# A change to a kernel

A Trainium2 kernel in raw Bass. Each change is traced through the code before it is run; then its result is given, and at the end why.

## The inputs

From the reference program:

~~~python
D_MODEL = 1024
BATCH = 1
SEQ = 512
DEPTH = 1
EPS = 1e-6
A_GROUPS = 8
A_GROUP_DIM = D_MODEL // A_GROUPS
A_WIDTH = A_GROUPS * A_GROUP_DIM
CHUNK = 128
B_HEADS = 8
B_HEAD_DIM = D_MODEL // 16
B_V_DIM = 2 * B_HEAD_DIM
QK_WIDTH = B_HEADS * 2 * B_HEAD_DIM
B_WIDTH = B_HEADS * B_V_DIM
Q_BLOCK = 128
IN_COLS = 2 * A_WIDTH + 2 * QK_WIDTH + B_WIDTH
N_GROUPS = 4
EXPERTS_PER_GROUP = 8
N_EXPERTS = N_GROUPS * EXPERTS_PER_GROUP
TOP_K = 2
D_EXPERT = D_MODEL // 4
MOE_BLOCK = 128
MEM_LEN = 256
HEAD_DIM = 64
NSA_HEADS = 8
NSA_GROUPS = 2
NSA_HPG = NSA_HEADS // NSA_GROUPS
NSA_WIDTH = NSA_HEADS * HEAD_DIM
KV_WIDTH = NSA_GROUPS * HEAD_DIM
CMP_BLOCK = 32
CMP_STRIDE = 16
CMP_HIDDEN = 256
SLC_BLOCK = 64
SLC_TOPK = 16
WINDOW = 512
NSA_Q_BLOCK = 64
FORCE = 1e6
CONV_WIDTH = 512
CONV_KSIZE = 31
MEM_HEADS = 4
MEM_HEAD_DIM = 128
MEM_WIDTH = MEM_HEADS * MEM_HEAD_DIM
N_BRANCH = 3
D_FF = -(-8 * D_MODEL // (3 * 256)) * 256
RMS_EPS = 1e-6
LN_EPS = 1e-5
def setup_inputs(seed=0):
    out = dict(first_inputs(seed))
    for name, value in second_inputs(seed + 1).items():
        if name != "x":
            out[name + "_2"] = value
    return out
def setup_inputs(seed=0):
    import zlib
    import numpy as np
    out = dict(_drawn_inputs(seed))
    spreads = {}
    factors = {'v_norm_g': 3.743,
     'b_s': 2.961,
     'q_norm_g': 4.238,
     'k_norm_g': 2.86,
     'lambda_k1': 5.195,
     'lambda_q2': 5.584,
     'sub_norm_g': 3.944,
     'b_gate': 3.786,
     'b_rg': 5.837,
     'b_re': 4.757,
     'norm_mix_2': 8.0,
     'nsa_qk_norm_2': 8.0,
     'cmp_pos_2': 46.296,
     'conv_b_2': 47.61,
     'conv_ln_g_2': 40.009,
     'conv_ln_b_2': 198.599,
     'norm_mem_2': 8.0,
     'mem_qk_norm_2': 8.0,
     'norm_ffn_2': 14.405}
    for name, (base, spread) in spreads.items():
        noise = np.random.default_rng([zlib.crc32(name.encode()), seed]).standard_normal(out[name].shape)
        drawn = base * np.exp(spread * noise) if base else spread * noise
        out[name] = __import__('jax').numpy.asarray(drawn.astype(out[name].dtype))
    for name, factor in factors.items():
        out[name] = (out[name] * factor).astype(out[name].dtype)
    return out
~~~

## The kernel

This version passes the check below. Parts that the changes do not touch are left out, as marked.

~~~python
from contextlib import ExitStack
import numpy as np
import concourse.bass as bass
from concourse import mybir
ALU = mybir.AluOpType
ACT = mybir.ActivationFunctionType
F32 = mybir.dt.float32
AX = mybir.AxisListType.X
P = 128
D = 1024
T = 512
KD = D // P
NT = T // P
HEADS1 = 8
# ... lines 15 to 28 left out
CH = 1024
R = 6
RS = 4
R32 = mybir.dt.float32r
CPE = 3 * FE
PAIRS = EPG // 2
# ... lines 35 to 41 stand in the diff
NCHUNK = 0
for _name, _n in COUNTS:
    C0[_name] = NCHUNK
# ... lines 45 to 47 left out
def split_no(c):
    return c if c < MOE0 else c - (MOE1 - MOE0) - (CMP1 - CMP0 if c >= CMP1 else 0)
# ... lines 50 to 65 left out
def score_items(kind):
# ... lines 67 to 71 left out
        maps = ("s", "w", "c")
    else:
# ... lines 74 to 80 stand in the diff
        def sem(name):
            return ctx.enter_context(nc.semaphore(name))
        psum = ctx.enter_context(nc.psum_tensor("psum", [P, 8, 512], F32))
        area_at = -(-nc.sbuf_base // 32) * 32
        area = sb("area", [P, 60, 512])
        area_r = [nc.alloc_sbuf_tensor_at(f"area_r{i}", [P, 2, 512], R32, offset=area_at + 4096 * i) for i in range(30)]
        def tr(i):
            return area_r[i // 2][:, i % 2, :]
# ... lines 89 to 98 left out
        ident = sb("ident", [P, P])
# ... lines 100 to 103 left out
        root = sb("root", [P, 2, 512])
        eps = sb("eps", [P, 2])
        pick = sb("pick", [P, 15])
# ... lines 107 to 109 left out
        den = sb("den", [P, 16])
# ... lines 111 to 122 left out
        weights_used = sem("weights_used")
        w_hi, w_lo = sem("w_hi"), sem("w_lo")
        x_in, params_in, mem_in = sem("x_in"), sem("params_in"), sem("mem_in")
        consts = sem("consts")
        dve_self = sem("dve_self")
        def tile(i, n=512):
            return area[:, i, 0:n]
        def flat(i, n):
            return area[:, i:i + -(-n // 512), :].rearrange("p a b -> p (a b)")[:, 0:n]
# ... lines 132 to 145 stand in the diff
        tok_hi = rounded("tok_hi", 16, [P, NT, D])
        tok_lo = rounded("tok_lo", 24, [P, NT, D])
# ... lines 148 to 155 left out
        before = row[:, 256:384]
# ... lines 157 to 164 left out
        for name in ("d", "n", "m"):
            for part in ("s", "nm", "e", "p", "t", "pt", "o", "ov"):
                st[name + part] = sem(f"att{name}_{part}")
# ... lines 168 to 174 stand in the diff
                     "sp_T", "sp_hT", "sp_yh", "sp_yl", "sp_s", "sp_x", "vm_out",
                     "vsw_out", "gn_mm", "gn_act", "kv_raw", "kv_x2", "kv_xp", "cmp_gelu", "cmp_mm", "cmp_out", "cmp_root",
                     "conv_sig", "conv_out", "conv_pool", "on_rec", "on_bc", "on_norm", "ya_split", "conv_u", "ln_sum", "ln_d", "ln_sq", "ln_root", "ln_n", "ln_out",
# ... lines 178 to 200 left out
        def rhs_of(pair):
            if pair is None:
                return lambda k: (mem_part(MEMH, k), mem_part(MEML, k))
            return lambda k: (tr(pair[0] + k), tr(pair[1] + k))
# ... lines 205 to 216 left out
        def att_value(kind, h, m, b):
            if kind == "diff":
                return flat(VB, NT * D).rearrange("p (t n) -> p t n", t=NT)[:, b, P * h:P * h + P]
            if kind == "nsa":
                g = h // 4
                if m == "c":
                    return vc[0:NCMP, g, :]
                return vsw[:, b, (0 if m == "s" else 128) + 64 * g:(0 if m == "s" else 128) + 64 * g + 64]
            return tile(VM + b)[:, P * h:P * h + P]
        TURNED = {"diff": (1,), "nsa": ("s", "w", "c"), "mem": (0,)}
        PRE = {"diff": "d", "nsa": "n", "mem": "m"}
# ... lines 228 to 233 stand in the diff
            for k in range(KD):
                sp.dma_start(tile(X0 + k), xT[k]).then_inc(x_in, 16)
            def load(c, slot):
                sp.dma_start(ring[:, slot, :], stream[bass.ds(c, 1)].rearrange("a p n -> p (a n)")).then_inc(
                    loads[slot], 16)
            def segment(lo, hi, freed, less):
                turns = (hi - lo) // R
                with sp.Fori(0, turns) as t:
                    for s in range(R):
                        sp.wait_ge(freed, t * R + (lo + s - less))
# ... lines 244 to 255 left out
        def _(pool):
            steps = [0]
            def link(ins):
                steps[0] += 1
                ins.then_inc(consts, 1)
                pool.wait_ge(consts, steps[0])
# ... lines 262 to 292 left out
            def split(lo, hi):
                turns = (hi - lo) // 12
                with pool.Fori(0, turns) as t:
                    for j in range(12):
                        low(t * 12 + (split_no(lo) + j + 1), lo + j)
                for c in range(lo + 12 * turns, hi):
                    low(split_no(c) + 1, c)
            def low(count, c):
                pool.wait_ge(w_hi, count)
                nc.gpsimd.tensor_tensor(ring_lo[:, c % RS, :], ring[:, c % R, :], ring_hi[:, c % RS, :].bitcast(F32),
                                        ALU.subtract).then_inc(w_lo, 1)
            split(0, C0["vb"] + RS)
# ... lines 305 to 321 stand in the diff
                           allow_small_or_imprecise_dtypes=True).then_inc(S("consts2"), 1)
            pool.wait_ge(S("consts2"), 1)
# ... lines 324 to 329 left out
            with pool.If(crowded == 1):
                pool.wait_ge(S("ct_out"), 1)
                pool.dma_start(cT_dram, ct[:, :]).then_inc(S("ct_dram_ok"), 16)
# ... lines 333 to 355 left out
        def _(pe):
            def wait_chunk(c):
                pe.wait_ge(w_lo, split_no(c) + 1)
            def mm(out, lhsT, rhs, first, last):
                return nc.tensor.matmul(out, lhsT, rhs, start=first, stop=last)
            def mm3(out, lhsT, rhs, first, last):
                mm(out, lhsT[0], rhs[0], first, False)
                mm(out, lhsT[0], rhs[1], False, False)
                return mm(out, lhsT[1], rhs[0], False, last)
            def parts(c, lo, hi):
                return ring_hi[:, c % RS, lo:hi], ring_lo[:, c % RS, lo:hi]
            def by_tile(c, bank, rhs, n=T, off=0, nk=KD, used=True):
                wait_chunk(c)
                for k in range(nk):
                    ins = mm3(psum[:, bank, 0:n], parts(c, off + P * k, off + P * k + P), rhs(k), k == 0, k == nk - 1)
                if used:
                    ins.then_inc(weights_used, 1)
                return ins
# ... lines 374 to 378 left out
            def token_major(c, banks, lhs, nt, ready):
                for kp in range(4):
# ... lines 381 to 388 left out
                    ins.then_inc(weights_used, 1)
            def normed(name, entries, lag=2, prior=None):
                n_e = len(entries)
                for j in range(n_e + lag):
# ... lines 393 to 399 left out
                    if j >= lag:
# ... lines 401 to 403 left out
                        if jj >= 2:
                            pe.wait_ge(S(name + "root"), jj - 1)
# ... lines 406 to 412 stand in the diff
                    if u < len(units):
                        h, i = units[u]
                        for mi, m in enumerate(maps):
# ... lines 416 to 420 left out
                            ins = mm(psum[:, t % 4, 0:n], q, k, True, not masked and kind != "diff")
                            if masked:
                                ins = mm(psum[:, t % 4, n - P:n], slopes[:, 0, :], diagbig[:], False, True)
# ... lines 424 to 429 stand in the diff
                            r = (u - 2) * nt + ri
                            t = (u - 2) * nm + maps.index(m)
                            n = att_map(kind, h, i, m)[2]
                            pe.wait_ge(S(a + "p"), r + 1)
                            if r >= 2:
                                pe.wait_ge(S(a + "pt"), r - 1)
# ... lines 436 to 448 stand in the diff
                                 for b in range(-(-att_map(kind, h, i, m)[2] // P))]
# ... lines 450 to 456 stand in the diff
                def of(k):
                    if do:
                        pe.wait_ge(ready, base + k + 1)
                    return tr(hi + k), tr(lo + k)
                return of
# ... lines 462 to 473 left out
            va = flat(VA, NT * D).rearrange("p (t n) -> p t n", t=NT)
# ... lines 475 to 482 left out
            for hf in range(2):
                if hf:
                    pe.wait_ge(S("z_out"), 8)
                token_major(C0["vb"] + 4 * hf, 4 * hf, tokens(HH1, HL1), NT, lambda k: None)
            pe.wait_ge(S("vb_out"), 4)
# ... lines 488 to 519 stand in the diff
            for t in range(NT):
                for k in range(KD):
                    ins = mm(psum[:, 6, 36 * t:36 * t + 36], tile(HF + k)[:, P * t:P * t + P], wr[:, k, :],
                             k == 0, k == KD - 1)
            ins.then_inc(S("lg_mm"), 1)
            pe.wait_ge(S("rt_out"), 1)
# ... lines 526 to 533 left out
            def gathered():
                for b in range(2 * NT):
                    i, half = divmod(b, 2)
# ... lines 537 to 679 left out
            wg = sml[:, S0["wg"][0]:S0["wg"][1]].rearrange("p (k n) -> p k n", k=KD)
# ... lines 681 to 751 left out
            for m in range(KD):
                for j in range(6):
# ... lines 754 to 762 left out
                    elif j == 3:
                        by_tile(c + 3, n % 8, rhs_of((ONH, ONL)), nk=4, used=False).then_inc(S("g2_on"), 1)
                    elif j == 4:
                        by_tile(c + 3, n % 8, rhs_of((CVH, CVL)), off=512, nk=4)
                    else:
                        by_tile(c + 4, n % 8, rhs_of((OMH, OML)), nk=4)
# ... lines 769 to 775 stand in the diff
                    pe.wait_ge(S("xf_out"), KD)
                for f in range(FH):
                    if f >= 4:
                        pe.wait_ge(S("ff_out"), FH * half + f - 3)
                    for w in range(2):
                        by_tile(C0[f"ffn{half}"] + 2 * f + w, 2 * (f % 4) + w,
                                waited(FFH, FFL, S("normout"), KD * NB["nf"], f == 0 and w == 0 and half == 0))
                for f in range(FH):
                    c = C0[f"down{half}"] + f
                    wait_chunk(c)
                    for m in (6, 7, 0, 1, 2, 3, 4, 5):
                        if f == 0:
                            pe.wait_ge(S("ff_out"), FH * half + (FH - 3 if m >= 6 else FH - 2 + m // 2))
# ... lines 789 to 792 left out
                    if f < FH - 1:
                        ins.then_inc(weights_used, 1)
# ... lines 795 to 798 left out
        def _(act):
            def A(out, in_, f, bias=0.0, scale=1.0, accum=None):
                if accum is not None:
                    return nc.scalar.activation(out, in_, f, bias=bias, scale=scale, accum_out=accum)
                return nc.scalar.activation(out, in_, f, bias=bias, scale=scale)
# ... lines 804 to 807 left out
            def follow(n):
                for q in range(used[0] + 1, n + 1):
                    act.wait_ge(weights_used, q)
                    c = q - 1 + RS
                    if c < MOE0 or MOE1 <= c < CMP0 or CMP1 <= c < NCHUNK:
                        high(c)
                used[0] = max(used[0], n)
            def norm(name, src, sq, n=T, ready=None, bank=7, then=None):
                for k in range(KD):
                    if ready is not None:
                        ready(k)
                    A(sq(k), src(k), ACT.Square).then_inc(S("normsq"), 1)
# ... lines 820 to 822 left out
                A(root[:, 0, 0:n], psum[:, bank, 0:n], ACT.Sqrt, bias=eps[:, 0:1], scale=1.0 / D).then_inc(
                    S("normroot"), 1)
            def normed(name, entries, lag=1):
                for j in range(len(entries) + lag):
                    if j < len(entries):
# ... lines 828 to 831 left out
                        A(tile((SCR if name == "qk" else SCR2) + j % 2, n), psum[:, j % 4, 0:n], ACT.Square).then_inc(S(name + "sq"), 1)
                    if j >= lag:
                        jj = j - lag
                        n, inv = entries[jj][2], entries[jj][6]
                        act.wait_ge(S(name + "sum"), jj + 1)
                        if jj >= 2:
# ... lines 838 to 859 stand in the diff
                                ins = A(p, psum[:, t % 4, 0:n], ACT.Exp, negm[:, t % 16:t % 16 + 1], 1.0,
                                        den[:, t % 16:t % 16 + 1])
                            ins.then_inc(S(a + "e"), 1)
                    if 2 <= u < len(units) + 2:
                        h, i = units[u - 2]
                        for ri, m in enumerate(TURNED[kind]):
                            r = (u - 2) * nt + ri
                            n = att_map(kind, h, i, m)[2]
                            w, nb = min(n, P), -(-n // P)
                            act.wait_ge(S(a + "t"), r + 1)
                            if r >= 4:
                                act.wait_ge(S(a + "o"), (r - 4) // nt + 1)
                            A(area[0:w, PTS[kind] + r % 4, 0:P * nb], psum[0:w, 4 + r % 2, 0:P * nb], ACT.Copy).then_inc(
                                S(a + "pt"), 1)
                    if u >= 3 and (u - 3) % per == per - 1:
                        grp = (u - 3) // per
# ... lines 876 to 882 stand in the diff
            norm("n1", lambda k: tile(X0 + k), lambda k: tile(SCR + k),
                 ready=lambda k: act.wait_ge(x_in, 16 * KD) if k == 0 else None,
                 then=lambda: [high(c) for c in range(RS)])
            for hf in range(2):
                follow(C0["va"] + 4 * hf + 4)
                for t in range(NT):
                    if hf:
                        act.wait_ge(S("va_ss"), t + 1)
                    A(tile(SCR + t), psum[:, 4 * hf + t, :], ACT.Square).then_inc(S("va_sq"), 1)
# ... lines 892 to 894 left out
            for j in range(8):
                follow(C0["u"] + j + 1)
                A(tile(U + j), psum[:, j % 4, :], ACT.Copy).then_inc(S("u_out"), 1)
            vb = flat(VB, NT * D).rearrange("p (t n) -> p t n", t=NT)
            for hf in range(2):
                follow(C0["vb"] + 4 * hf + 4)
                for t in range(NT):
                    A(vb[:, t, 512 * hf:512 * hf + 512], psum[:, 4 * hf + t, :], ACT.Copy).then_inc(S("vb_out"), 1)
# ... lines 903 to 930 stand in the diff
            norm("n2", lambda k: tile(X + k), lambda k: tile(HF + k), ready=after_out1)
            act.wait_ge(S("rt_max"), 1)
            A(rt[:, 1, :, 0:GROUPS], rt[:, 1, :, 0:GROUPS], ACT.Exp).then_inc(S("rt_exp"), 1)
            act.wait_ge(S("rt_max"), 2)
            A(rs[:, 5, :], rs[:, 4, :], ACT.Exp).then_inc(S("rt_exp"), 1)
            def gathered():
                for b in range(2 * NT):
                    i, half = divmod(b, 2)
                    act.wait_ge(S("ht_mm"), b + 1)
                    A(tok_hi[:, i, 512 * half:512 * half + 512], psum[:, b, :], ACT.Copy).then_inc(S("ht_hi"), 1)
                with act.Fori(0, GROUPS) as g:
                    for p in range(PAIRS):
                        act.wait_ge(S("sp_t"), g * PAIRS + (p + 1))
                        A(selT[:, p, :], psum[:, p, :], ACT.Copy).then_inc(S("sp_selT"), 1)
                    for m in range(0, KD, 2):
                        act.wait_ge(S("sp_g"), g * KD + (m + 1))
                        A(tile(HG + m), psum[:, 4 + m % 4, :], ACT.Copy).then_inc(S("sp_ga"), 1)
                    def silu(p):
                        for ex in range(2):
                            half = slice(64 * ex, 64 * ex + 64)
                            act.wait_ge(weights_used, g * CPG + (C0["moe"] + GC["h", p] + 4 * ex + 4))
# ... lines 952 to 1070 left out
        def _(dve):
# ... lines 1072 to 1076 left out
            def link(ins):
                mark(ins)
                dve.wait_ge(dve_self, steps[0])
            def split(hi, lo, raw):
                link(V.tensor_copy(hi, raw))
                return V.tensor_tensor(lo, raw, hi.bitcast(F32), ALU.subtract)
# ... lines 1083 to 1113 left out
            def attention(kind, between=None):
                units, maps = score_items(kind)
                a, nm, nt = PRE[kind], len(maps), len(TURNED[kind])
                for u in range(len(units) + 1):
                    if u < len(units):
                        h, i = units[u]
# ... lines 1120 to 1126 stand in the diff
                                dve.wait_ge(S("nt"), t - 7)
                            if m == "c":
                                link(V.tensor_tensor(p, s, cmpneg[:, i, :], ALU.add))
                                src = p
                            else:
                                src = s
                            V.tensor_reduce(neg, src, AX, ALU.max, negate=True).then_inc(S(a + "nm"), 1)
                    if u >= 1:
                        h, i = units[u - 1]
# ... lines 1136 to 1142 stand in the diff
                                link(V.tensor_reduce(d, p, AX, ALU.add))
                                link(V.tensor_scalar(d, d, 0.5, None, ALU.max))
                            link(V.reciprocal(d, d))
                            if kind == "diff" and m == 0:
# ... lines 1147 to 1153 stand in the diff
                                V.tensor_scalar(p, p, d, gn[:, i, col:col + 1], ALU.mult, ALU.mult).then_inc(
                                    S(a + "p"), 1)
                            else:
                                V.tensor_scalar(p, p, d, None, ALU.mult).then_inc(S(a + "p"), 1)
                    if between is not None:
                        between(u)
# ... lines 1160 to 1163 left out
            V.tensor_scalar(kgs[:, 0:1], par("kg"), 0.125, None, ALU.mult).then_inc(S("lam_ok"), 1)
            V.tensor_scalar(kgs[:, 1:2], par("nsag"), 0.125, None, ALU.mult).then_inc(S("lam_ok"), 1)
            V.tensor_scalar(kgs[:, 2:3], par("memg"), float(P) ** -0.5, None, ALU.mult).then_inc(S("lam_ok"), 1)
            V.tensor_scalar(kgs[:, 3:4], par("subg"), 1.0 - LAM_INIT, None, ALU.mult).then_inc(S("lam_ok"), 1)
            lam = row[:, ROWS["lam"][0]:ROWS["lam"][1]].rearrange("p (a b n) -> p a b n", a=2, b=2)
            link(V.tensor_tensor(lamp[:], lam[:, :, 0, :], lam[:, :, 1, :], ALU.mult))
            V.tensor_reduce(lamt[:, 0:2], lamp[:], AX, ALU.add).then_inc(S("lam_e"), 1)
            dve.wait_ge(S("lam_ok"), 4)
            dve.wait_ge(consts, 21)
            va = flat(VA, NT * D).rearrange("p (t n) -> p t n", t=NT)
            for hf in range(2):
# ... lines 1175 to 1180 left out
                for t in range(NT):
                    V.tensor_tensor(va[:, t, 512 * hf:512 * hf + 512].rearrange("p (g n) -> p g n", g=4),
                                    psum[:, 4 * hf + t, :].rearrange("p (g n) -> p g n", g=4),
                                    vss[:, 4 * hf + t, :].unsqueeze(2).to_broadcast([P, 4, P]),
                                    ALU.mult).then_inc(S("va_out"), 1)
            for g in range(8):
# ... lines 1187 to 1189 left out
                V.scalar_tensor_tensor(out=z, in0=psum[:, 4 + g % 4, :].rearrange("p (c n) -> p c n", c=NT),
                                       scalar=par("gv", g), in1=bs, op0=ALU.mult, op1=ALU.add).then_inc(S("z_out"), 1)
# ... lines 1192 to 1194 left out
            normed("qk", qk_entries(), lambda j, to: tile(to))
            dve.wait_ge(S("lam_e"), 2)
            link(V.tensor_tensor(lamt[:, 5:6], lamt[:, 3:4], lamt[:, 2:3], ALU.subtract))
            link(V.tensor_scalar(lamt[:, 4:5], lamt[:, 5:6], -LAM_INIT, None, ALU.add))
# ... lines 1199 to 1221 stand in the diff
                V.tensor_tensor(tile(X + m), psum[:, m % 4, :], tile(X + m), ALU.add).then_inc(S("x1_out"), 1)
            norm("n2", lambda k: tile(X + k), lambda k: tile(HF + k), None, None, "norm2")
# ... lines 1224 to 1233 left out
            dve.wait_ge(S("lg_mm"), 1)
# ... lines 1235 to 1237 left out
            V.tensor_tensor(GX[:, :, 0:GROUPS], gl, bc(rs[:, 0, :], GROUPS), ALU.subtract).then_inc(S("rt_max"), 1)
# ... lines 1239 to 1253 left out
            V.tensor_tensor(rs[:, 4, :], rs[:, 2, :], rs[:, 1, :], ALU.subtract).then_inc(S("rt_max"), 1)
            V.tensor_tensor(EQ[:, :, 0:EXPERTS], h1, h2, ALU.add).then_inc(S("rt_out"), 1)
# ... lines 1256 to 1264 left out
            V.tensor_tensor(CB[:, :, 0:EXPERTS], h1, h2, ALU.add).then_inc(S("rt_out"), 1)
# ... lines 1266 to 1273 left out
            def gathered():
                for b in range(2 * NT):
                    i, half = divmod(b, 2)
# ... lines 1277 to 1291 left out
                with dve.Fori(0, GROUPS) as g:
# ... lines 1293 to 1299 left out
                    def hidden(p):
                        for ex in range(2):
                            half = slice(64 * ex, 64 * ex + 64)
# ... lines 1303 to 1307 left out
                    def turned(p):
                        dve.wait_ge(S("sp_T"), g * PAIRS + (p + 1))
                        src = psum[:, 2 * (p % 2), 0:256].rearrange("p (f n) -> p f n", f=FE)
                        for ex in range(2):
                            half = slice(64 * ex, 64 * ex + 64)
                            V.tensor_copy(hT[ex][:, :, half], src[:, :, half]).then_inc(S("sp_hT"), 1)
                    def low(p):
                        dve.wait_ge(S("sp_yh"), g * PAIRS + (p + 1))
                        V.tensor_tensor(yt_lo[:, p, :].rearrange("p (a b) -> p a b", a=2),
                                        psum[:, 4 + 2 * (p % 2):6 + 2 * (p % 2), :],
                                        yt_hi[:, p, :].bitcast(F32).rearrange("p (a b) -> p a b", a=2),
                                        ALU.subtract).then_inc(S("sp_yl"), 1)
# ... lines 1320 to 1335 left out
                V.tensor_copy(ct[:, :], psum[0:EXPERTS, 6, :]).then_inc(S("ct_out"), 1)
# ... lines 1337 to 1400 left out
            attention("nsa", between=lambda u: conv_taps(30 + u, min(31 + u, 2 * TAPS)))
# ... lines 1402 to 1411 left out
            for c in range(CONVT):
                V.tensor_tensor(tile(CV + c), tile(CV + c), root[:, 0, :], ALU.mult).then_inc(S("ln_n"), 1)
            dve.wait_ge(S("mov"), 4)
            for c in range(CONVT):
                split(tr(OMH + c), tr(OML + c), tile(OM + c)).then_inc(S("br_split"), 1)
            for c in range(CONVT):
                dve.wait_ge(S("ln_out"), c + 1)
                split(tr(CVH + c), tr(CVL + c), tile(CV + c)).then_inc(S("br_split"), 1)
            for m in range(KD):
                g = [tile(GATE2 + (3 * m + j) % 6) for j in range(3)]
                for j in range(3):
# ... lines 1423 to 1425 left out
                    else:
                        dve.wait_ge(weights_used, C0["merge2"] + 5 * m + 3 + j)
                    V.tensor_tensor(g[j], g[j], psum[:, (6 * m + 3 + j) % 8, :], ALU.mult).then_inc(S("g2_out"), 1)
                dve.wait_ge(S("g2_out"), 3 * m + 2)
                link(V.tensor_tensor(g[0], g[0], g[1], ALU.add))
                dve.wait_ge(S("g2_out"), 3 * m + 3)
# ... lines 1432 to 1438 stand in the diff
                V.tensor_tensor(tile(X3 + m), psum[:, m % 4, :], tile(X3 + m), ALU.add).then_inc(S("x3_out"), 1)
            norm("nf", lambda k: tile(X3 + k), lambda k: tile(SCR2 + k), lambda k: tr(FFH + k), lambda k: tr(FFL + k),
                 "normffn")
            for half in range(2):
                for f in range(FH):
                    dve.wait_ge(S("ff_silu"), FH * half + f + 1)
                    dve.wait_ge(weights_used, C0[f"ffn{half}"] + 2 * f + 2)
                    link(V.tensor_tensor(tile(RAW + f % 4), tile(SIL + f % 4), psum[:, 2 * (f % 4) + 1, :], ALU.mult))
                    split(tr(AH + f), tr(AL + f), tile(RAW + f % 4)).then_inc(S("ff_out"), 1)
                for n, m in enumerate((6, 7, 0, 1, 2, 3, 4, 5)):
                    dve.wait_ge(S("fin"), KD * half + n + 1)
                    V.tensor_tensor(tile(X3 + m), psum[:, m, :], tile(X3 + m), ALU.add).then_inc(S("xf_out"), 1)
def tiles_by_m(w):
    k, m = w.shape
    return w.reshape(k // P, P, m // P, P).transpose(2, 1, 0, 3).reshape(m // P, P, k)
# ... lines 1454 to 1458 left out
def layout(a):
    g = lambda n: np.asarray(a[n])[0]
    w_in, w2in = g("w_in"), g("w_in_2")
    wg, ua, ub = tiles_by_m(g("w_gate")), tiles_by_m(g("w_up_a")), tiles_by_m(g("w_up_b"))
# ... lines 1463 to 1469 left out
    no = tiles_by_m(g("w_nsa_out_2").reshape(8, 64, D)[order].reshape(512, D))
    co, mo = tiles_by_m(g("w_conv_out_2")), tiles_by_m(g("w_mem_out_2"))
# ... lines 1472 to 1478 stand in the diff
    parts.append(np.concatenate([(h13 if k == "h" else w2p)[:, p] for k, p in SEQ], 1).reshape(-1, P, CH))
    mkv = g("w_mem_kv_2")
# ... lines 1481 to 1491 left out
    stream = np.concatenate(parts, 0)
    two = lambda v: np.concatenate([v, v])[:, None]
    small = np.concatenate([
# ... lines 1495 to 1504 left out
    rows = np.concatenate([g("b_s").reshape(-1), g("b_rg"), g("b_re"), g("lambda_q1"), g("lambda_k1"),
# ... lines 1506 to 1508 left out
def kernel(**inputs):
# ... lines 1510 to 1512 left out
    arrays = {k: np.ascontiguousarray(v) for k, v in layout(inputs).items()}
    args = [nc.dram_tensor(k, v.shape, F32, kind="ExternalInput").ap() for k, v in arrays.items()]
# ... lines 1515 to 1520 stand in the diff
~~~

## The check

Each version is built for the chip and then run in the instruction-level simulator with its race detector on. The run must end, and the outputs must be finite and agree with the reference within bounds. A version can fail by a data race, a semaphore race, a deadlock, NaN or inf, wrong values, a read of memory that it has not written, or a refusal by the build. The simulator fills memory that was never written with NaN and refuses most reads of bytes that still belong to an earlier tile.

## Change 1, to the kernel above

~~~diff
--- before.py
+++ after.py
@@ -35,7 +35,7 @@
 SLOTS = 64
 CPG = EPG * CPE
 SEQ = [("h", 0), ("h", 1), ("w", 0), ("h", 2), ("w", 1), ("h", 3), ("w", 2), ("w", 3)]
-COUNTS = [("va", 8), ("u", 8), ("vb", 8), ("qk", 16), ("merge1", 4 * KD), ("out1", KD),
+COUNTS = [("va", 8), ("u", 8), ("vb", 8), ("qk", 16), ("gate1", 2 * KD), ("merge1", 2 * KD), ("out1", KD),
           ("moe", EXPERTS * CPE), ("vsw", 2), ("kv2", 4), ("conv", 8), ("cmp", 8), ("q2", 8),
           ("km", 4), ("vm", 4), ("merge2", 5 * KD), ("out2", KD), ("ffn0", FT), ("down0", FH), ("ffn1", FT), ("down1", FH)]
 C0 = {}
@@ -74,7 +74,7 @@
         units = [(h, i) for h in range(4) for i in range(NT)]
         maps = (0,)
     return units, maps
-def block_program(nc, xT, memT, stream, small, rows, outT, cT_dram, x_dram):
+def block_program(nc, xT, memT, stream, small, rows, outT, cT_dram, x_dram, gates_dram):
     with ExitStack() as ctx:
         def sb(name, shape):
             return ctx.enter_context(nc.sbuf_tensor(name, shape, F32))
@@ -132,14 +132,16 @@
         def par(name, i=0, n=1):
             return sml[:, S0[name][0] + i:S0[name][0] + i + n]
         X0, HH1, HL1, U, K, VB, Q, SCR, PT = 40, 0, 8, 16, 24, 32, 40, 48, 56
-        YAH, YAL, YBH, YBL = 48, 16, 24, 32
-        GATE1, MERGED1, MGH, MGL = 40, [44, 45, 46, 47, 56, 57, 58, 59], 24, 32
+        YAH, YAL, YBH, YBL = K, U, VB, Q
+        STAGE1, GA1, GB1, MGH, MGL = 54, 0, 8, 24, 8
+        ONSQ = [48, 49, 50, 51, 52, 53, 56, 57]
         X = 0
         VA = K
         HF, HG, CBT = 48, 8, 16
         HH, HL, Q2, QM, KSW, KM, VM, VSW, UP, CV, ON, OM = 8, 16, 24, 28, 32, 34, 36, 38, 40, 4, 0, 40
         SCR2, PT2, KVC, X2, XP, MEMT, MEMH, MEML = 45, 53, 57, 55, 0, 49, 53, 0
         ONH, ONL, CVH, CVL, OMH, OML, GATE2 = 24, 28, 32, 36, 45, 49, 53
+        MGH2, MGL2 = 24, 32
         X3, FFH, FFL, AH, AL, SIL, RAW = 8, 16, 0, 24, 35, 46, 50
         def rounded(name, first, shape):
             return nc.alloc_sbuf_tensor_at(name, shape, R32, offset=area_at + 2048 * first)
@@ -168,7 +170,7 @@
         S = lambda name: st[name]
         NB = {"n1": 0, "n2": 1, "nx": 2, "nm": 3, "nf": 4}
         for name in ("va_sq", "va_ss", "va_root", "va_out", "u_out", "z_mm", "z_out", "vb_out", "lam_e", "lam_ok",
-                     "g1_act", "g1_out", "x1_out", "lg_mm", "rt_max", "rt_exp", "rt_out", "ctt", "ct_out",
+                     "g1_raw", "g1_kept", "g1_in", "g1_act", "g1_out", "x1_out", "lg_mm", "rt_max", "rt_exp", "rt_out", "ctt", "ct_out",
                      "ct_dram_ok", "cb_in", "fb_silu", "fb_c", "fb_hid", "fb_y", "fb_add", "mrg1", "mrg2",
                      "pos_mm", "consts2", "flag_ok", "moe_done", "ht_mm", "ht_hi", "ht_lo", "ht_zero",
                      "sp_sel", "sp_t", "sp_selT", "sp_c", "sp_cs", "sp_g", "sp_ga", "sp_gd", "sp_silu", "sp_hid",
@@ -228,6 +230,8 @@
         OUT = {"diff": Q, "nsa": ON, "mem": OM}
         SCRS = {"diff": SCR, "nsa": SCR2, "mem": SCR2}
         PTS = {"diff": PT, "nsa": PT2, "mem": PT2}
+        SLOTS_P = {"diff": 6, "nsa": 8, "mem": 8}
+        OUT_BANKS = {"diff": 1, "nsa": 2, "mem": 2}
         block = ctx.enter_context(nc.Block())
         @block.sync
         def _(sp):
@@ -305,17 +309,21 @@
             pool.wait_ge(S("z_mm"), 8)
             for h in range(HEADS1):
                 link(nc.gpsimd.tensor_scalar(slopes[:, h, :], ident[:], -2.0 ** (-(h + 1)), None, ALU.mult))
-            split(C0["vb"] + RS, C0["merge1"] + RS)
+            split(C0["vb"] + RS, C0["gate1"] + RS)
+            for n in range(2 * KD):
+                c = C0["gate1"] + RS + n
+                low(split_no(c) + 1, c)
+                if n % 2:
+                    k = n // 2
+                    pool.wait_ge(S("ds"), 8 * (k + 1))
+                    link(nc.gpsimd.tensor_copy(tr(YAH + k), tile(U + k)))
+                    nc.gpsimd.tensor_tensor(tr(YAL + k), tile(U + k), tr(YAH + k).bitcast(F32), ALU.subtract).then_inc(
+                        S("ya_split"), 1)
             pool.wait_ge(S("do"), 4 * HEADS1)
             heads = area[0:8, PT + 2:PT + 4, :].rearrange("p a (b n) -> p (a b) n", n=P)
             link(nc.gpsimd.memset(heads, 0.0))
             nc.gpsimd.affine_select(out=heads, in_=heads, compare_op=ALU.not_equal, fill=1.0, base=0,
                                     pattern=[[-1, HEADS1], [0, P]], channel_multiplier=1).then_inc(S("on_rec"), 1)
-            pool.wait_ge(S("dt"), 4 * HEADS1)
-            for k in range(KD):
-                link(nc.gpsimd.tensor_copy(tr(YAH + k), tile(U + k)))
-                nc.gpsimd.tensor_tensor(tr(YAL + k), tile(U + k), tr(YAH + k).bitcast(F32), ALU.subtract).then_inc(
-                    S("ya_split"), 1)
             split(C0["merge1"] + RS, MOE0)
             pool.wait_ge(S("z_out"), 8)
             nc.gpsimd.iota(slot, pattern=[[1, SLOTS]], base=0, channel_multiplier=0,
@@ -406,7 +414,7 @@
                         mm(psum[:, 4 + jj % 2, 0:n], mat[:], area[:, (SCR if name == "qk" else SCR2) + jj % 2, 0:n],
                            True, True).then_inc(
                             S(name + "sum"), 1)
-            def attention(kind):
+            def attention(kind, fill=None):
                 units, maps = score_items(kind)
                 a, nm, nt = PRE[kind], len(maps), len(TURNED[kind])
                 for u in range(len(units) + 3):
@@ -424,6 +432,8 @@
                             if kind == "diff":
                                 ins = mm(psum[:, t % 4, 0:n], slopes[:, h, :], dist[:, 512 - n:512], False, True)
                             ins.then_inc(S(a + "s"), 1)
+                        if fill is not None:
+                            fill(u)
                     if 2 <= u < len(units) + 2:
                         h, i = units[u - 2]
                         for ri, m in enumerate(TURNED[kind]):
@@ -436,13 +446,13 @@
                             for b in range(-(-n // P)):
                                 w = min(P, n - P * b)
                                 ins = nc.tensor.transpose(psum[0:w, 4 + r % 2, P * b:P * b + P],
-                                                          tile(SCRS[kind] + t % 8)[:, P * b:P * b + w], ident[:])
+                                                          tile(SCRS[kind] + t % SLOTS_P[kind])[:, P * b:P * b + w], ident[:])
                             ins.then_inc(S(a + "t"), 1)
                     if u >= 3:
                         h, i = units[u - 3]
                         grp = (u - 3) // (NT if kind != "nsa" else 2 * NT)
-                        if (u - 3) % (NT if kind != "nsa" else 2 * NT) == 0 and grp >= 2:
-                            pe.wait_ge(S(a + "ov"), grp - 1)
+                        if (u - 3) % (NT if kind != "nsa" else 2 * NT) == 0 and grp >= OUT_BANKS[kind]:
+                            pe.wait_ge(S(a + "ov"), grp - OUT_BANKS[kind] + 1)
                         pe.wait_ge(S(a + "pt"), (u - 2) * nt)
                         lo, hi = (64 * (h // 4), 64 * (h // 4) + 64) if kind == "nsa" else (0, P)
                         terms = [(ri, m, b) for ri, m in enumerate(TURNED[kind])
@@ -450,7 +460,7 @@
                         for x, (ri, m, b) in enumerate(terms):
                             r = (u - 3) * nt + ri
                             w = NCMP if m == "c" else P
-                            ins = mm(psum[lo:hi, 6 + grp % 2, P * i:P * i + P], att_value(kind, h, m, b),
+                            ins = mm(psum[lo:hi, 6 + grp % OUT_BANKS[kind], P * i:P * i + P], att_value(kind, h, m, b),
                                      area[0:w, PTS[kind] + r % 4, P * b:P * b + P], x == 0, x == len(terms) - 1)
                         ins.then_inc(S(a + "o"), 1)
             def waited(hi, lo, ready, base, do):
@@ -488,32 +498,59 @@
             normed("qk", qk_entries())
             pe.wait_ge(S("qkout"), 16)
             pe.wait_ge(consts, 21 + HEADS1)
-            attention("diff")
+            def gate1(u):
+                n, half = divmod(u, 2)
+                c = C0["gate1"] + n
+                if half == 0:
+                    wait_chunk(c)
+                    if n:
+                        pe.wait_ge(S("g1_raw"), n)
+                for k in range(4 * half, 4 * half + 4):
+                    ins = mm3(psum[:, 7, :], parts(c, P * k, P * k + P), (tr(HH1 + k), tr(HL1 + k)), k == 0, k == KD - 1)
+                if half:
+                    ins.then_inc(weights_used, 1)
+            attention("diff", fill=gate1)
+            def spread(lo, hi):
+                for h in range(lo, hi):
+                    if h >= 4:
+                        pe.wait_ge(S("on_norm"), h - 3)
+                    mm(psum[:, 4 + h % 4, :], area[0:8, PT + 2 + h // 4, P * (h % 4):P * (h % 4) + P],
+                       root[0:8, 0, :], True, True).then_inc(S("on_bc"), 1)
+            pe.wait_ge(S("ya_split"), 8)
             for m in range(KD):
-                c, b = C0["merge1"] + 4 * m, 4 * (m % 2)
-                for j in range(4):
-                    if m == 0 and j == 2:
-                        for h in range(8):
-                            pe.wait_ge(S("onsq"), h + 1)
-                            mm(psum[0:8, 6, :], pick[:, 7 - h:15 - h], tile(PT + h % 2), h == 0, h == 7).then_inc(
-                                S("onsum"), 1)
-                        pe.wait_ge(S("on_rec"), 2)
-                        for h in range(8):
-                            if h >= 4:
-                                pe.wait_ge(S("on_norm"), h - 3)
-                            mm(psum[:, 4 + h % 4, :], area[0:8, PT + 2 + h // 4, P * (h % 4):P * (h % 4) + P],
-                               root[0:8, 0, :], True, True).then_inc(S("on_bc"), 1)
-                    if m >= 2:
-                        pe.wait_ge(S("g1_act") if j < 2 else S("g1_out"), 2 * (m - 2) + j % 2 + 1)
-                    if m == 0 and j == 2:
-                        pe.wait_ge(S("ya_split"), 8)
-                    if m == 0 and j == 3:
-                        pe.wait_ge(S("onout"), 8)
-                    by_tile(c + j, b + j, rhs_of(((HH1, HL1), (HH1, HL1), (YAH, YAL), (YBH, YBL))[j]))
+                if m == 1:
+                    for h in range(8):
+                        pe.wait_ge(S("onsq"), h + 1)
+                        mm(psum[0:8, 6, :], pick[:, 7 - h:15 - h], tile(ONSQ[h]), h == 0, h == 7).then_inc(S("onsum"), 1)
+                elif m == 2:
+                    pe.wait_ge(S("on_rec"), 2)
+                    spread(0, 4)
+                elif m == 3:
+                    spread(4, 8)
+                elif m >= 4:
+                    pe.wait_ge(S("g1_out"), m - 3)
+                by_tile(C0["merge1"] + m, m % 4, rhs_of((YAH, YAL)))
+            pe.wait_ge(S("onout"), 8)
             for m in range(KD):
                 if m >= 4:
+                    pe.wait_ge(S("g1_out"), KD + m - 3)
+                by_tile(C0["merge1"] + KD + m, 4 + m % 4, rhs_of((YBH, YBL)))
+            for m in range(2):
+                c = C0["out1"] + m
+                wait_chunk(c)
+                for k in range(KD - 1):
+                    if m == 0:
+                        pe.wait_ge(S("mrg1"), k + 1)
+                    mm3(psum[:, m, :], parts(c, P * k, P * k + P), (tr(MGH + k), tr(MGL + k)), k == 0, False)
+            pe.wait_ge(S("mrg1"), KD)
+            for m in range(2):
+                k = KD - 1
+                mm3(psum[:, m, :], parts(C0["out1"] + m, P * k, P * k + P), (tr(MGH + k), tr(MGL + k)), False,
+                    True).then_inc(weights_used, 1)
+            for m in range(2, KD):
+                if m >= 4:
                     pe.wait_ge(S("x1_out"), m - 3)
-                by_tile(C0["out1"] + m, m % 4, waited(MGH, MGL, S("mrg1"), KD, m == 0))
+                by_tile(C0["out1"] + m, m % 4, rhs_of((MGH, MGL)))
             norm_sum("n2", lambda k: tile(SCR + k))
             wr = sml[:, S0["wr"][0]:S0["wr"][1]].rearrange("p (k n) -> p k n", k=KD)
             pe.wait_ge(S("normout"), KD * NB["n2"] + 8)
@@ -769,7 +806,7 @@
             for m in range(KD):
                 if m >= 4:
                     pe.wait_ge(S("x3_out"), m - 3)
-                by_tile(C0["out2"] + m, m % 4, waited(MGH, MGL, S("mrg2"), KD, m == 0))
+                by_tile(C0["out2"] + m, m % 4, waited(MGH2, MGL2, S("mrg2"), KD, m == 0))
             norm_sum("nf", lambda k: tile(SCR2 + k))
             for half in range(2):
                 if half:
@@ -838,22 +875,24 @@
                             act.wait_ge(S(name + "out"), jj - 1)
                         A(root[:, jj % 2, 0:n], psum[:, 4 + jj % 2, 0:n], ACT.Sqrt, bias=eps[:, 0:1],
                           scale=inv).then_inc(S(name + "root"), 1)
-            def attention(kind):
+            def attention(kind, fill=None):
                 units, maps = score_items(kind)
                 a, nm, nt = PRE[kind], len(maps), len(TURNED[kind])
                 per = NT if kind != "nsa" else 2 * NT
                 for u in range(len(units) + 3):
+                    if fill is not None:
+                        fill(u)
                     if u < len(units):
                         h, i = units[u]
                         for mi, m in enumerate(maps):
                             t = u * nm + mi
                             n = att_map(kind, h, i, m)[2]
                             act.wait_ge(S(a + "nm"), t + 1)
-                            if t >= 8 and kind == "diff":
-                                act.wait_ge(S("dt"), (t - 8) // 2 + 1)
-                            elif t >= 8 and m != "c":
+                            if t >= 6 and kind == "diff":
+                                act.wait_ge(S("dt"), (t - 6) // 2 + 1)
+                            elif t >= 8 and kind != "diff" and m != "c":
                                 act.wait_ge(S(a + "t"), t - 7)
-                            p = tile(SCRS[kind] + t % 8, n)
+                            p = tile(SCRS[kind] + t % SLOTS_P[kind], n)
                             if m == "c":
                                 ins = A(p, p, ACT.Exp, negm[:, t % 16:t % 16 + 1], 1.0, den[:, t % 16:t % 16 + 1])
                             else:
@@ -876,7 +915,7 @@
                         act.wait_ge(S(a + "o"), u - 2)
                         if kind == "mem" and grp == 0:
                             act.wait_ge(S("conv_pool"), 2 * TAPS)
-                        A(tile(OUT[kind] + grp), psum[:, 6 + grp % 2, :], ACT.Copy).then_inc(S(a + "ov"), 1)
+                        A(tile(OUT[kind] + grp), psum[:, 6 + grp % OUT_BANKS[kind], :], ACT.Copy).then_inc(S(a + "ov"), 1)
             act.dma_start(sml[:], small).then_inc(params_in, 16)
             act.dma_start(row[:], rows.partition_broadcast(P).rearrange("p a n -> p (a n)")).then_inc(params_in, 16)
             act.wait_ge(consts, 5)
@@ -903,28 +942,41 @@
             normed("qk", qk_entries())
             act.wait_ge(S("lam_e"), 1)
             A(lamt[:, 2:4], lamt[:, 0:2], ACT.Exp).then_inc(S("lam_e"), 1)
-            attention("diff")
+            def gate1(u):
+                if u % 2 == 0 and 2 <= u <= 4 * KD:
+                    n = u // 2 - 1
+                    act.wait_ge(weights_used, C0["gate1"] + n + 1)
+                    if n >= 2:
+                        act.wait_ge(S("g1_kept"), 16 * (n - 1))
+                    A(tile(STAGE1 + n % 2), psum[:, 7, :], ACT.Copy).then_inc(S("g1_raw"), 1)
+                    follow(C0["gate1"] + n + 1)
+                elif u % 2 and 3 <= u:
+                    n = u // 2 - 1
+                    act.wait_ge(S("g1_raw"), n + 1)
+                    act.dma_start(gates_dram[n], tile(STAGE1 + n % 2)).then_inc(S("g1_kept"), 16)
+            attention("diff", fill=gate1)
+            act.wait_ge(S("do"), 4 * HEADS1)
             for j in range(8):
                 act.wait_ge(S("dov"), j + 1)
-                if j == 0:
-                    act.wait_ge(S("do"), 4 * HEADS1)
-                if j >= 2:
-                    act.wait_ge(S("onsum"), j - 1)
-                A(tile(PT + j % 2), tile(Q + j), ACT.Square).then_inc(S("onsq"), 1)
-            follow(C0["merge1"] + 2)
+                A(tile(ONSQ[j]), tile(Q + j), ACT.Square).then_inc(S("onsq"), 1)
+            act.wait_ge(S("g1_kept"), 16 * 2 * KD)
+            for j in range(2):
+                for m in range(KD):
+                    act.dma_start(tile((GA1, GB1)[j] + m), gates_dram[2 * m + j]).then_inc(S("g1_in"), 16)
+            follow(C0["merge1"] + 1)
             act.wait_ge(S("onsum"), 8)
             A(root[0:8, 0, :], psum[0:8, 6, :], ACT.Sqrt, eps[0:8, 0:1], 1.0 / P).then_inc(S("onroot"), 1)
-            act.wait_ge(S("onout"), 8)
-            for m in range(KD):
-                if m >= 2:
-                    act.wait_ge(S("mrg1"), m - 1)
-                for j in range(2):
-                    follow(C0["merge1"] + 4 * m + j + 1)
-                    A(tile(GATE1 + (2 * m + j) % 4), psum[:, 4 * (m % 2) + j, :], ACT.Sigmoid,
-                      par("bgate", 8 * j + m)).then_inc(S("g1_act"), 1)
-            follow(C0["out1"])
-            for k in range(KD):
-                act.dma_start(tile(X + k), xT[k]).then_inc(x_in, 16)
+            act.wait_ge(S("g1_in"), 16 * 2 * KD)
+            for j in range(2):
+                for m in range(KD):
+                    t = tile((GA1, GB1)[j] + m)
+                    A(t, t, ACT.Sigmoid, par("bgate", 8 * j + m)).then_inc(S("g1_act"), 1)
+                    follow(C0["merge1"] + KD * j + m + 1)
+                    if j and m:
+                        act.wait_ge(S("mrg1"), m)
+                        act.dma_start(tile(X + m - 1), xT[m - 1]).then_inc(x_in, 16)
+            act.wait_ge(S("mrg1"), KD)
+            act.dma_start(tile(X + KD - 1), xT[KD - 1]).then_inc(x_in, 16)
             def after_out1(k):
                 follow(C0["out1"] + k + 1)
                 act.wait_ge(S("x1_out"), k + 1)
@@ -1120,7 +1172,7 @@
                         for mi, m in enumerate(maps):
                             t = u * nm + mi
                             n = att_map(kind, h, i, m)[2]
-                            s, p = psum[:, t % 4, 0:n], tile(SCRS[kind] + t % 8, n)
+                            s, p = psum[:, t % 4, 0:n], tile(SCRS[kind] + t % SLOTS_P[kind], n)
                             neg = negm[:, t % 16:t % 16 + 1]
                             dve.wait_ge(S(a + "s"), t + 1)
                             if t >= 8 and m == "c":
@@ -1136,7 +1188,7 @@
                         for mi, m in enumerate(maps):
                             t = (u - 1) * nm + mi
                             n = att_map(kind, h, i, m)[2]
-                            p, d = tile(SCRS[kind] + t % 8, n), den[:, t % 16:t % 16 + 1]
+                            p, d = tile(SCRS[kind] + t % SLOTS_P[kind], n), den[:, t % 16:t % 16 + 1]
                             dve.wait_ge(S(a + "e"), t + 1)
                             if m == "c":
                                 link(V.tensor_tensor(p, p, cmp01[:, i, :], ALU.mult))
@@ -1147,7 +1199,7 @@
                                 link(V.tensor_scalar(p, p, d, None, ALU.mult))
                             elif kind == "diff":
                                 link(V.tensor_scalar(d, d, lamt[:, 4:5], None, ALU.mult))
-                                V.scalar_tensor_tensor(out=p, in0=p, scalar=d, in1=tile(SCRS[kind] + (t - 1) % 8, n),
+                                V.scalar_tensor_tensor(out=p, in0=p, scalar=d, in1=tile(SCRS[kind] + (t - 1) % SLOTS_P[kind], n),
                                                        op0=ALU.mult, op1=ALU.add).then_inc(S(a + "p"), 1)
                             elif kind == "nsa":
                                 col = 3 * h + maps_gate[m]
@@ -1199,23 +1251,26 @@
             attention("diff")
             dve.wait_ge(S("onroot"), 1)
             V.reciprocal(root[0:8, 0, :], root[0:8, 0, :]).then_inc(S("on_rec"), 1)
+            def gated(j, m):
+                t = tile((GA1, GB1)[j] + m)
+                dve.wait_ge(S("g1_act"), KD * j + m + 1)
+                dve.wait_ge(weights_used, C0["merge1"] + KD * j + m + 1)
+                V.tensor_tensor(t, t, psum[:, 4 * j + m % 4, :], ALU.mult).then_inc(S("g1_out"), 1)
             for h in range(8):
                 dve.wait_ge(S("on_bc"), h + 1)
                 V.scalar_tensor_tensor(out=tile(Q + h), in0=tile(Q + h), scalar=kgs[:, 3:4], in1=psum[:, 4 + h % 4, :],
                                        op0=ALU.mult, op1=ALU.mult).then_inc(S("on_norm"), 1)
                 dve.wait_ge(S("on_norm"), h + 1)
                 split(tr(YBH + h), tr(YBL + h), tile(Q + h)).then_inc(S("onout"), 1)
+                if h == 3:
+                    gated(0, 0)
+            for m in range(1, KD):
+                gated(0, m)
             for m in range(KD):
-                g = [tile(GATE1 + (2 * m + j) % 4) for j in range(2)]
-                for j in range(2):
-                    dve.wait_ge(S("g1_act"), 2 * m + j + 1)
-                    dve.wait_ge(weights_used, C0["merge1"] + 4 * m + 3 + j)
-                    V.tensor_tensor(g[j], g[j], psum[:, 4 * (m % 2) + 2 + j, :], ALU.mult).then_inc(S("g1_out"), 1)
-                dve.wait_ge(S("g1_out"), 2 * m + 2)
-                V.tensor_tensor(tile(MERGED1[m]), g[0], g[1], ALU.add).then_inc(S("mrg1"), 1)
-            for k in range(KD):
-                dve.wait_ge(S("mrg1"), KD)
-                split(tr(MGH + k), tr(MGL + k), tile(MERGED1[k])).then_inc(S("mrg1"), 1)
+                gated(1, m)
+                dve.wait_ge(S("g1_out"), KD + m + 1)
+                link(V.tensor_tensor(tile(MGL + m), tile(GA1 + m), tile(GB1 + m), ALU.add))
+                split(tr(MGH + m), tr(MGL + m), tile(MGL + m)).then_inc(S("mrg1"), 1)
             dve.wait_ge(x_in, 2 * 16 * KD)
             for m in range(KD):
                 dve.wait_ge(weights_used, C0["out1"] + m + 1)
@@ -1432,7 +1487,7 @@
                 V.tensor_tensor(tile(m), g[0], g[2], ALU.add).then_inc(S("mrg2"), 1)
             for k in range(KD):
                 dve.wait_ge(S("mrg2"), KD)
-                split(tr(MGH + k), tr(MGL + k), tile(k)).then_inc(S("mrg2"), 1)
+                split(tr(MGH2 + k), tr(MGL2 + k), tile(k)).then_inc(S("mrg2"), 1)
             dve.wait_ge(x_in, 3 * 16 * KD)
             for m in range(KD):
                 dve.wait_ge(weights_used, C0["out2"] + m + 1)
@@ -1472,7 +1527,7 @@
     w1, w3, w2 = g("w1"), g("w3"), g("w2")
     parts = [token_major(w_in[:, 1024:2048], 512, 2), tiles_by_m(w_in[:, 0:1024]),
              token_major(w_in[:, 4096:5120], 512, 2), tiles_by_m(w_in[:, 2048:4096]),
-             np.stack([wg[:8], wg[8:], ua, ub], 1).reshape(32, P, CH), tiles_by_m(g("w_out"))]
+             np.stack([wg[:8], wg[8:]], 1).reshape(16, P, CH), ua, ub, tiles_by_m(g("w_out"))]
     h13 = np.concatenate([w1, w3], 2).reshape(GROUPS, EPG, 4, 2, P, 512).transpose(0, 1, 2, 4, 3, 5).reshape(
         GROUPS, PAIRS, 8, P, CH)
     w2p = w2.reshape(GROUPS, PAIRS, 4, P, CH)
@@ -1515,6 +1570,7 @@
     out = nc.dram_tensor("outT", (KD, P, T), F32, kind="ExternalOutput").ap()
     scratch = nc.dram_tensor("combineT", (EXPERTS, T), F32).ap()
     x_kept = nc.dram_tensor("x_kept", (KD, P, T), F32).ap()
-    block_program(nc, *args, out, scratch, x_kept)
+    gates = nc.dram_tensor("gates", (2 * KD, P, T), F32).ap()
+    block_program(nc, *args, out, scratch, x_kept, gates)
     r = _run(nc, [arrays], core_ids=[0])
     return np.ascontiguousarray(r.results[0]["outT"].reshape(D, T).T.reshape(1, T, D))
~~~

### Trace

1. Hunks in order.
- COUNTS splits 32 merge1 chunks into gate1 (16) and merge1 (16).
- A `gates_dram` argument appears. Tile maps change: YAH=24, YAL=16, YBH=32, YBL=40, STAGE1=54, GA1=0, GB1=8, MGH=24, MGL=8, ONSQ={48..53,56,57}, and MGH2/MGL2 keep the old 24/32.
- Semaphores g1_raw, g1_kept and g1_in are added. SLOTS_P is 6 for diff, OUT_BANKS is 1 for diff.
- Pool moves the ya split into the gate1 span, gated by `ds`.
- PE attention gains `fill`; slots are mod 6 and the output is in bank 6 only. gate1 accumulates in bank 7. The norm, merge and out1 blocks are reordered.
- ACT gains a fill that copies bank 7 to STAGE1 and sends it to DRAM, then reloads, applies sigmoids, and loads X per tile.
- DVE merges per tile. Second-layer names, host weight order and DRAM scratch follow.

2. Weight order. The host stacks `[wg[:8], wg[8:]]` into 16 chunks interleaved as 2m+j, then ua and ub. PE gate1 takes chunk n, ACT stores `gates_dram[n]`, and the reload `gates_dram[2 * m + j]` matches. merge1 + m is ua and merge1 + 8 + m is ub. The total stays 32, so later chunk numbers do not move.

3. Does a score slot get reused too early? Scores use 48 + t%6. For t=2u, (t-6)//2+1 = u-2; for t=2u+1 it is also u-2. At u=3 the wait is dt>=1, so unit 0 has been transposed, and slots 0 and 1 are free. At u=31 it is dt>=29, covering unit 28, whose t=56 shares slot 2 with t=62. Map 0 is read by DVE before `p`, which precedes that transpose. Closed.

4. Single output bank 6. At u=4·grp+3 PE waits dov >= grp. ACT increments it at u=4·grp+2 after do >= 4·grp, which PE reaches at its own u=4·grp+2. For grp=1: PE at 7 waits for ACT at 6, which waits do>=4, given by PE at 6. No cycle.

5. Bank 7. PE fill at u=2n waits g1_raw>=n. ACT gives value n at u=2n, after weights_used gate1+n, which PE gave at u=2n-1. ACT's iteration 2n-1 needs transposes of PE iteration 2n-1, already issued. n=1: PE at 2 waits on ACT's fill at 2. n=15: PE at 30 waits on ACT's fill at 30. ACT copies the last one at u=32. No cycle.

6. Pool progress. low for gate1+4+n needs the high from ACT at u=2n+2. After odd n it waits ds>=4(n+1). PE needs chunk gate1+j+4 at u=2j+8, when ds is 4j+18, above the at most 4j needed before item j. For the last, k=7 wants ds 64, all scores. No deadlock. Writing YAH+k over K+k after 8(k+1) scores is safe if head k's scores alone read K+k; att_map is left out, so that is not decided. The YAL write over U+k is in place with its source.

7. The STAGE1 ring: which DMAs are in flight at each wait? Lines: `if n >= 2: act.wait_ge(S("g1_kept"), 16 * (n - 1))` before writing `tile(STAGE1 + n % 2)`, and on odd u `act.dma_start(gates_dram[n], tile(STAGE1 + n % 2)).then_inc(S("g1_kept"), 16)`.
- u=2: copy 0 into tile 54. u=3: DMA 0 issued.
- u=4: copy 1 into tile 55, no wait. u=5: DMA 1 issued after g1_raw>=2 only.
- u=6: n=2, wait g1_kept>=16, then overwrite tile 54, DMA 0's source.
Both DMA 0 and DMA 1 have been issued by then, both incrementing g1_kept. Does something hold DMA 1 until DMA 0 has landed? Between u=3 and u=5 ACT waits on nm, dt, o, weights_used and g1_raw, none raised by DMA 0. So 16 may be composed of increments from both.

8. Could one queue make that sound? The Trainium skill's DMA page says each DMA's sixteen increments come from engines that finish independently, that completion is not FIFO per issuing engine, and that two DMAs in flight sharing one semaphore can satisfy a wait before the first has landed; it asks for one semaphore per in-flight slot. Middle trip: u=18, n=8, wait 112, DMAs 0..7 issued, possible total 128. Last: u=32, n=15, wait 224, DMAs 0..14 issued, possible total 240. The excess of 16 exists at every n from 2 to 15, so each of these fourteen waits can be met by different increments. The weight loads, by contrast, use `loads[slot]`. This stays open as a fault.

9. Other DMA waits. g1_kept 256 before the reload is the full total; g1_in 256 is the full total; x_in 2·16·8 is the full total. These have one way of being met.

10. Reload targets 0..15 held HH1/HL1; g1_kept 256 follows ACT's copy of chunk 15, after PE's last read. X+m-1 loads after mrg1>=m, when GA1+m-1 has been added. Closed.

11. ONSQ tiles 48..53, 56, 57 are written after do>=32, so no transposes or value products remain; heads use 58 and 59. onsum in bank 6 follows onsq, hence dov 8. spread into banks 4..7 follows on_rec>=2, with one increment from Pool and one from DVE, both required.

12. Merge banks. A uses m%4 with g1_out>=m-3; B uses 4+m%4 after onout 8, then g1_out>=8+m-3. out1 in banks 0..3 follows g1_out 12, past A's eight readers. MGH over YAH: gated(1,0) waits for chunk merge1+8, after all YA reads. MGL+m is GB1+m in place, with `link` before the split. The YBL split over Q+h follows onroot, after all squares. Closed.

13. DVE places gated(0,0) after h==3; PE issues spread(4,8) before chunk 3, needing on_norm 1..4, which are already given. Chunk 4 waits g1_out 1, available then. No cycle.

14. Ranking: the one fault found is the g1_kept wait, met first at ACT's u=6 with 16 while DMAs 0 and 1 share the semaphore. It is built into every schedule as an ambiguous wait; the overwrite of tile 54 under DMA 0 is its consequence. The expected report is a semaphore race, with a pass possible only if the checker treats these stores as completing in order.

Verdict before the run: it fails with a semaphore race (chance of passing: 20 in 100).

### Result

The version failed with a semaphore race.

~~~text
SemaphoreRace: Activation (I-10134) waits for semaphore $173 g1_kept >= 16, which can be met by Activation (I-10100) (incremented it to 16) and also by Activation (I-10123) (incremented it to 32): on hardware the wait may pass after either.
~~~

## Trying a fix

Steps 7 and 8 found it: g1_kept >= 16 guards the reuse of tile 54, while I-10100 and I-10123, the stores of chunks 0 and 1, both feed $173. Each staging slot needs its own count; `g1_in`, idle until the reload, can serve the odd slot.

~~~diff
--- before.py
+++ after.py
@@ -948,5 +948,5 @@
                     act.wait_ge(weights_used, C0["gate1"] + n + 1)
                     if n >= 2:
-                        act.wait_ge(S("g1_kept"), 16 * (n - 1))
+                        act.wait_ge(S("g1_in" if n % 2 else "g1_kept"), 16 * (n // 2))
                     A(tile(STAGE1 + n % 2), psum[:, 7, :], ACT.Copy).then_inc(S("g1_raw"), 1)
                     follow(C0["gate1"] + n + 1)
@@ -954,5 +954,6 @@
                     n = u // 2 - 1
                     act.wait_ge(S("g1_raw"), n + 1)
-                    act.dma_start(gates_dram[n], tile(STAGE1 + n % 2)).then_inc(S("g1_kept"), 16)
+                    act.dma_start(gates_dram[n], tile(STAGE1 + n % 2)).then_inc(
+                        S("g1_in" if n % 2 else "g1_kept"), 16)
             attention("diff", fill=gate1)
             act.wait_ge(S("do"), 4 * HEADS1)
@@ -960,5 +961,6 @@
                 act.wait_ge(S("dov"), j + 1)
                 A(tile(ONSQ[j]), tile(Q + j), ACT.Square).then_inc(S("onsq"), 1)
-            act.wait_ge(S("g1_kept"), 16 * 2 * KD)
+            act.wait_ge(S("g1_kept"), 16 * KD)
+            act.wait_ge(S("g1_in"), 16 * KD)
             for j in range(2):
                 for m in range(KD):
@@ -967,5 +969,5 @@
             act.wait_ge(S("onsum"), 8)
             A(root[0:8, 0, :], psum[0:8, 6, :], ACT.Sqrt, eps[0:8, 0:1], 1.0 / P).then_inc(S("onroot"), 1)
-            act.wait_ge(S("g1_in"), 16 * 2 * KD)
+            act.wait_ge(S("g1_in"), 16 * 3 * KD)
             for j in range(2):
                 for m in range(KD):
~~~

Before copy n, its slot has issued exactly n // 2 stores, so the wait takes their full total; the next store follows it. Both slots end at 128, and sixteen reloads raise `g1_in` from 128 to 384. No semaphore is added. The risks are a miscounted total, which would deadlock if too high, and a hidden race in the reordered merge or the weight pipeline, part of which is left out. The recount favours a pass. Chance of passing: 82 in 100.

The patched version passed the check.

The run confirms that the count per stage slot satisfies the race detector and that `g1_in` can carry the odd slot and then the reload; the patched version was not run on a chip. It is a cure: at each reuse the awaited total holds only finished stores of that slot. The staging and its two-deep overlap stay. The printed waits show no other place to mend.

## Why change 1 failed

The rule that decides the case is on the Trainium skill's DMA page: a DMA's increments come from engines that finish independently, and completion is not in order per issuing engine, so when two DMAs in flight share one semaphore, a wait for less than their total can pass before the first has landed.

Before the change no such wait was needed: the gates stayed on the chip in the `GATE1` tiles, and nothing stored them to DRAM.

By that page a chip is exposed as well: the copy could replace tile 54 while DMA 0 still reads it and spoil a stored gate. Not run.

The trace in hindsight. Steps 7 and 8 decided it, with the right pair, semaphore and value. The numbers 112 against 128, 224 against 240, and fourteen waits recount correctly.

Step 7 is false in a detail, "ACT waits on nm, dt, o": the line `if r >= 4` with r = u-2 puts the first wait on `do` at u=6, so none falls between u=3 and u=5. The lines of `high`, and any wait in them, are not printed.

Step 11 holds, but its "hence dov 8" skips a link: the first matmul waits `onsq` 1, whose square waited for `dov` 1; ACT's queue order, with all eight copies ahead of the first square, covers the rest.

Step 6 rested on left-out `att_map`; the patched version keeps those lines and passed, which settles that doubt for the checker.

To carry over. When a change stages data through alternating buffers with DMAs, count, at each buffer reuse, the increments that the DMAs already issued can give to the awaited semaphore. If that total exceeds the wait value, the wait proves that this buffer's DMA has finished only where the DMAs beyond the value are ordered after the increments that it counts, for example because they were issued after a wait for those.
